# A change to a kernel

A Trainium2 kernel in raw Bass. Each change is traced through the code before it is run; then its result is given, and at the end why.

## The inputs

From the reference program:

~~~python
D_MODEL = 1024
BATCH = 1
SEQ = 256
DEPTH = 1
MIX_WIDTH = D_MODEL
HEAD_DIM = 64
SWA_Q_HEADS = 8
SWA_KV_HEADS = 2
SWA_GROUP = SWA_Q_HEADS // SWA_KV_HEADS
WINDOW = 128
BLOCK = 128
DIFF_HEADS = 4
DIFF_VDIM = 2 * HEAD_DIM
Q_BLOCK = 128
SWA_Q_COLS = SWA_Q_HEADS * HEAD_DIM
SWA_KV_COLS = SWA_KV_HEADS * HEAD_DIM
DIFF_QK_COLS = DIFF_HEADS * 2 * HEAD_DIM
DIFF_V_COLS = DIFF_HEADS * DIFF_VDIM
IN_COLS = SWA_Q_COLS + 2 * SWA_KV_COLS + 2 * DIFF_QK_COLS + DIFF_V_COLS
SWA_OUT = SWA_Q_HEADS * HEAD_DIM
DIFF_OUT = DIFF_HEADS * DIFF_VDIM
MEM_LEN = 256
CROSS_HEADS = 4
CROSS_HEAD_DIM = D_MODEL // CROSS_HEADS
D_FF = 4 * D_MODEL
ROPE_THETA = 10000.0
NORM_EPS = 1e-5
DEPTH_2 = 2
D_FF_2 = 2816
N_EVEN = (DEPTH_2 + 1) // 2
N_ODD = DEPTH_2 // 2
N_ADA = 9
EPS = 1e-6
NEG_INF = -1e30
CONV_WIDTH = 512
CONV_GROUPS = 8
CONV_TAPS = 3
MLA_HEADS = 8
MLA_NOPE = 64
MLA_ROPE = 32
MLA_V = 64
Q_LORA = 256
KV_LORA = 128
HY_IN = 3 * CONV_WIDTH + Q_LORA + KV_LORA + MLA_ROPE
def setup_inputs(seed=0):
    out = dict(first_inputs(seed))
    for name, value in second_inputs(seed + 1).items():
        if name != "x":
            out[name + "_2"] = value
    return out
def setup_inputs(seed=0):
    import zlib
    import numpy as np
    out = dict(_drawn_inputs(seed))
    spreads = {}
    factors = {'g_mix': 3.006,
     'sinks': 7.919,
     'lambda_q1': 3.711,
     'lambda_k2': 8.0,
     'g_diff': 4.324,
     'g_cross': 8.0,
     'g_mem': 8.0,
     'g_mlp': 3.185,
     'g_final': 2.747,
     'norm_g_2': 5.022,
     'final_g_2': 8.43,
     'hy_q_norm_2': 60.353,
     'hy_kv_norm_2': 64.0,
     'nsa_cmp_pe_2': 57.976,
     'nsa_gate_b_2': 64.0,
     'nsa_cmp_w1_2': 3.115}
    for name, (base, spread) in spreads.items():
        noise = np.random.default_rng([zlib.crc32(name.encode()), seed]).standard_normal(out[name].shape)
        drawn = base * np.exp(spread * noise) if base else spread * noise
        out[name] = __import__('jax').numpy.asarray(drawn.astype(out[name].dtype))
    for name, factor in factors.items():
        out[name] = (out[name] * factor).astype(out[name].dtype)
    return out
~~~

## The kernel

This version passes the check below. Parts that the changes do not touch are left out, as marked.

~~~python
import itertools
import math
from contextlib import ExitStack
import numpy as np
import concourse.bass as bass
from concourse import mybir
F32 = mybir.dt.float32
F32R = mybir.dt.float32r
I32 = mybir.dt.int32
ALU = mybir.AluOpType
ACT = mybir.ActivationFunctionType
AX = mybir.AxisListType
P = 128
S = 256
NT = S // P
D = 1024
# ... lines 17 to 22 left out
UNIT = 2048
RING = 3
WIDE = RING + 1
# ... lines 26 to 44 left out
        self.who = []
# ... lines 46 to 49 left out
        return sum(engine in w for w in self.who[:n + 1])
# ... lines 51 to 56 left out
class Plan:
    def __init__(self, A):
        self.A = A
        self.T, self.U = Turns(), Turns()
# ... lines 61 to 63 left out
        self.wide = False
# ... lines 65 to 68 left out
        self.groups = []
# ... lines 70 to 90 left out
        self.last_fill = None
# ... lines 92 to 96 left out
        self.keys_turned = []
# ... lines 98 to 100 left out
        self.slots.append(dict(n=WIDE if self.wide else RING, zc=self.zc_left))
# ... lines 102 to 105 left out
    def place_splits(self):
        last, zc = [None] * WIDE, None
        for u, s in enumerate(self.slots):
# ... lines 109 to 112 left out
            zc = s["zc"] or zc
# ... lines 114 to 123 left out
    def stage(self, kind, **kw):
        kw["kind"] = kind
        self.stages.append(kw)
        return kw
# ... lines 128 to 132 left out
        inner, self.stages = self.stages, outer
        return [("stage", st) for st in inner]
    def linear(self, w, K, N, dst, name, chunk0=0, side=None, tables=False, flush=None, lhs="a",
               blocks=None, inner=None, wide=None):
        kcs = K // P
        out, n_unit = [], 0
        head = self.edge_open is not None
# ... lines 140 to 143 left out
        for c0, w_, to in blocks:
# ... lines 145 to 148 left out
            for k0 in range(0, kcs, per):
                new, done = not whole or c0 == 0, k0 + per == kcs and (not whole or c0 + w_ == N)
                a0, a1 = (0, N) if whole else (c0, c0 + w_)
                if n_unit == wide:
                    self.wide = False
                if new:
                    u = self.unit(lambda j, k0=k0, a0=a0, a1=a1, per=per: wv[:, k0:k0 + per, a0:a1], per, a1 - a0)
                if head and not out and k0 == per:
                    post = self.edge_post(u)
                splits = self.tick(u - 1) if new and not (head and n_unit == 0) else []
                if k0 + per < kcs:
                    self.mark_w(u)
                else:
                    self.last_fill = fills[-1]
# ... lines 163 to 170 stand in the diff
                    ev.append(("tables", {}))
                if inner and n_unit in inner:
                    ev += self.nested(inner[n_unit])
                parts.append(dict(u=u, k0=k0, per=per, ev=ev, splits=splits, off=c0 - a0,
                                  width=a1 - a0, end=k0 + per == kcs))
                n_unit += 1
            out.append((c0, w_, parts, fills, to, post))
        return self.stage("linear", blocks=out, dst=dst, chunk0=chunk0, name=name, left=left, side=side, lhs=lhs)
    def out_begin(self, w, gate=None, k0=0):
        wv = w.rearrange("(k p) n -> p k n", p=P)
        last = self.groups[-1]["g"]
        return dict(w=wv, gate=gate, k0=k0, banks=[2 * ((last + 1 + nb) % 2) for nb in range(2)],
                    taken=[last - 1 + nb for nb in range(2)])
    def out_unit(self, o, k0, nb):
        return self.unit(lambda j: o["w"][:, k0:k0 + 4, 512 * nb:512 * nb + 512], 4, 512)
    def out_first(self, o, nb, tts=(0, 1)):
# ... lines 187 to 192 left out
    def out_rest(self, o):
        k0 = 4 - o["k0"]
# ... lines 195 to 199 left out
        ev = [self.ada_unit() for nb in range(2)]
# ... lines 201 to 205 left out
        return dict(acc0=acc0, low=low, host=host, banks=[[o["banks"][nb] + tt for nb in range(2)] for tt in range(NT)], gate=o["gate"])
    def edge(self, acc, scale=None, shift=None, eps=1e-6, mod=None, rescale=False, last=False):
        st = dict(acc=acc, scale=scale, shift=shift, eps=eps, mod=mod, last=last)
# ... lines 209 to 233 left out
        for who in "AD":
# ... lines 235 to 250 left out
        st, self.edge_open = self.edge_open, None
        st["turns"].append(self.rounds(2, ["D", "A"]))
        return dict(kind="edge_post", edge=st, splits=self.tick(b - 2, b + 1))
# ... lines 254 to 256 left out
        st = dict(n=n, src=src, width=width, scale=scale, shift=shift, chunk0=chunk0, eps=eps, to=to,
                  turn=len(self.T.who), need=self.last_fill)
        for who in "AD":
            self.n_squares[who] += 1
        self.n_rstd += 2
        st.update(squares=dict(self.n_squares), rstd=[self.n_rstd - 1, self.n_rstd])
# ... lines 263 to 265 left out
        for who in "AD":
# ... lines 267 to 269 left out
    def norm_turn(self, st, col0=0, width=None, **to):
        st = dict(st, col0=col0, width=width or st["width"], lo0=self.norm_rounds, hi0=self.n_hi, **to)
# ... lines 272 to 277 left out
        self.stage("norm_turn", **st)
        return st
    def norm_split(self, st):
        self.stage("norm_split", **st)
    def gate(self, layer, m):
        self.n_gates += 1
        self.ada_needed(layer, m)
        last = max(self.ada_done[layer, 2 * m + i] for i in range(2))
# ... lines 286 to 292 stand in the diff
        for c in range(c0, c0 + 4):
            self.left[c] = ("T", r[(c - c0) // 2])
        self.stage("o_T", chunk0=c0, rounds=r, ready=ready, n=n)
    def o_turn_tiles(self, c0, ready, n=None):
        r = self.rounds(2, "AD")
        for c in range(c0, c0 + 4):
            self.left[c] = ("tile", r)
        self.stage("o_T", chunk0=c0, rounds=r, ready=ready, n=n, tiles=True)
# ... lines 301 to 304 left out
    def ada_unit(self):
        out = []
        for m in list(self.ada_open):
            m["age"] += 1
            out += self.ada_step(m)
        latest = self.ada_open[-1] if self.ada_open else None
        if self.ada_todo and self.ada_room >= 6 and (latest is None or latest["age"] >= self.ada_every[self.ada_n % 2]):
            out += self.ada_start()
        self.ada_room -= 1
        return out
# ... lines 315 to 343 left out
    def mlp(self, kind, w_up, w_down, n, hb, gate, name):
# ... lines 345 to 347 left out
        ups, downs = (4, 4), ((2, 2) if kind == "relu2" else (2,))
# ... lines 349 to 418 left out
        return dict(acc0=acc0, low=low, host=host, banks=[[2 * tt + nb for nb in range(2)] for tt in range(NT)],
                    gate=gate and (self.n_gates, gate[2]))
# ... lines 421 to 463 left out
def make_plan(A):
# ... lines 465 to 471 left out
    def mem_stats():
        mem.append(p.norm_stats("mem", D, ("prm", G_MEM), eps=1e-5))
# ... lines 474 to 477 left out
    p.linear(A["w_in"][0], D, 2304, "z", "w_in", tables=True, inner={3: mem_stats, 4: mem_rows, 5: mem_first})
    after_in = p.last_fill
    p.norm_split(p.norm_turn(mem[0], 4, 512, to="a", chunk0=4))
# ... lines 481 to 490 stand in the diff
        diff(1)[1]()
        p.o_turn_tiles(4, "diff")
    def early(nb, *tts):
        return lambda: p.out_first(out[0], nb, tts or (0, 1))
    def diff(tt):
        return (lambda: p.stage("diff_sums", tt=tt, fill=p.groups[2 * tt + 1]["fill"]),
                lambda: p.stage("diff_scale", tt=tt))
    def last_fill():
        return p.groups[-1]["fill"]
    def first_end():
        p.o_turn_tiles(0, "U", last_fill())
        p.out_first(out[0], 1, (1,))
    def rest_then_early():
        p.o_turn(4, "U", last_fill())
        p.out_first(out[0], 1)
    attend("first", list(p.keys_turned), A["w_out"][0], None,
# ... lines 507 to 515 stand in the diff
    p.wide, p.zc_left = True, (p.groups[-1]["fill"], 0)
    p.edge(acc, ("prm", G_MLP), eps=1e-5)
    acc = p.mlp("relu2", A["w_up"][0], A["w_down"][0], N1, HB1, None, "mlp")
    for layer in range(2):
# ... lines 520 to 522 left out
        if layer == 0:
            latents = []
            def latent_stats():
                latents.append(p.norm_stats("cq", 256, ("prm", Q_NORM), to="h"))
                latents.append(p.norm_stats("ckv", 128, ("prm", KV_NORM), chunk0=2, to="h"))
            def latent_norms():
                turned = []
                for st in latents:
                    p.norm_rows(st)
                    turned.append(p.norm_turn(st))
                for st in turned:
                    p.norm_split(st)
            def ups():
                p.linear(A["hy_w_uq_2"][0], 256, 768, "z", "uq", lhs="h")
                p.linear(A["hy_w_ukv_2"][0], 128, 1024, "z768", "ukv", lhs="h", chunk0=2)
            def pack():
                p.stage("mla_pack", after=p.last_fill)
            turned = []
# ... lines 541 to 556 stand in the diff
            p.ada_until(69)
            acc = p.out_rest(out[0])
            p.wide, p.zc_left = True, (p.groups[-1]["fill"], 1)
        else:
            turned, r_cmp = [], []
            def keys():
                p.turned("k_nsa", 2, ["A", "A"])
                turned.extend(p.keys_turned)
            def rows():
                p.turned("w_nsa", 1, ["A"])
# ... lines 567 to 584 left out
            def cmp_out():
# ... lines 586 to 589 left out
            p.linear(A["nsa_w_in_2"][0], D, 1840, "z", "nsa_in", flush=5,
                     blocks=[(1024, 512, "z"), (1536, 304, "z"), (0, 512, "z"), (512, 512, "z")],
                     inner={2: keys, 3: rows, 5: hidden, 6: turn_hid, 7: cmp_out})
# ... lines 593 to 607 left out
def attention_groups(p, which):
    spec = []
    if which == "first":
        for t in range(NT):
            spec += [dict(kind="diff", t=t, h0=h, nh=4) for h in (0, 2)]
        for t in range(NT):
            spec += [dict(kind="swa", t=t, h0=h, nh=4) for h in (0, 4)]
    elif which == "cross":
        spec = [dict(kind="cross", t=t, h0=h, nh=2) for h in (0, 2) for t in range(NT)]
    elif which == "mla":
        spec = [dict(kind="mla", t=t, h0=h, nh=4) for t in range(NT) for h in (0, 4)]
    else:
        for br in (0, 1):
            spec += [dict(kind="nsa", br=br, t=t, h0=h, nh=4) for t in range(NT) for h in (0, 4, 8, 12)]
        spec += [dict(kind="cmp", t=t, h0=h, nh=8) for h in (0, 8) for t in range(NT)]
    first = len(p.groups)
    for i, g in enumerate(spec):
        g["g"] = first + i
        g["psum"] = g["kind"] in ("swa", "diff", "mla", "cross")
        p.n_taken += not g["psum"]
        g["taken"] = p.n_taken
        g["nk"] = S if g["kind"] == "cross" else (NC if g["kind"] == "cmp" else (g["t"] + 1) * P)
        nkc = 1 if g["kind"] == "cmp" else g["nk"] // P
        heads = {"diff": [0, 2], "cmp": [0, 1]}.get(g["kind"], list(range(g["nh"])))
        g["turn"] = [(h, kc) for h in heads for kc in range(nkc)]
        g["nkc"] = nkc
    p.groups += spec
    return spec
def attention_turns(p, spec, nest):
    inner = {}
    for i in range(len(spec) + 3):
        if 1 <= i <= len(spec):
            g = spec[i - 1]
            n = (len(g["turn"]) + 3) // 4
            g["rounds"] = [p.T.add("A") for k in range(n)]
            if g["kind"] in ("diff", "cmp"):
                p.mixed += 1
                g["mixed"] = p.mixed
        if 2 <= i < len(spec) + 2:
            spec[i - 2]["fill"] = p.U.add("D")
        if i in nest:
            inner[i] = [st for what, st in p.nested(nest[i])]
    return inner
def build(nc, A, out):
    p = make_plan(A)
    ctx = ExitStack()
    with ctx:
# ... lines 655 to 670 left out
        kz = sb("kz", [12, S])
# ... lines 672 to 674 left out
        gbc = sb("gbc", [D])
# ... lines 676 to 722 left out
        with nc.sbuf_tensor("zc", [P, NT, 2048], F32) as zc:
            pass
        wide = sb("wide", [2, UNIT], F32R)
# ... lines 726 to 730 left out
        ps = ctx.enter_context(nc.psum_tensor("ps", [P, 8, 512], F32))
# ... lines 732 to 743 left out
        t_ready, t_act, t_dve = sem("t_ready"), sem("t_act"), sem("t_dve")
# ... lines 745 to 766 left out
        cmp_r, cmp_rhi, cmp_rlo = sem("cmp_rows"), sem("cmp_rows_hi"), sem("cmp_rows_lo")
        gl_ready, gates_ready, stored = sem("gate_logits"), sem("gates_ready"), sem("stored")
        T, U = p.T, p.U
# ... lines 770 to 773 left out
        def wait_emptied(eng, turns, n, j=0):
            n_ = n(j if isinstance(j, int) else 2)
            for who, s in (("A", t_act if turns is T else u_act), ("D", t_dve if turns is T else u_dve)):
                if who in turns.who[n_]:
                    eng.wait_ge(s, at(j, lambda j: turns.emptied(who, n(j))))
# ... lines 779 to 805 left out
        def src_of(st):
            return {"mem": zc[:, :, 0:D], "cq": z[:, :, 1536:1792], "ckv": z[:, :, 1792:1920]}[st["src"]]
        def norm_dst(st):
# ... lines 809 to 817 stand in the diff
        def part(tt):
            return sp[:, tt, 512:1024]
        def flat(t):
# ... lines 821 to 836 left out
        def transposes(st):
            items, dst = [], []
            def pair(src, c0, to):
                items.append([(src[:, tt, c0 + k * P:c0 + (k + 1) * P], k * S + tt * P, P)
                              for k in range(2) for tt in range(NT)])
                if to is not None:
                    dst.append([(to, 0, P, 0, 512)])
            def shared_keys(c0, k0):
                items.append([(z[:, tt, c0:c0 + P], tt * P, P) for tt in range(NT)])
                dst.append([(kz[HD * (i % 2):HD * (i % 2) + HD, k0 + i:k0 + i + 1, :], HD * (i // 2), HD, 0, S)
                            for i in range(4)])
            kind = st["kind"]
            if kind == "qk1":
                for r in range(4):
                    pair(z, 256 * r + (0 if r < 2 else 256), qT[:, 2 * r:2 * r + 2, :])
                shared_keys(512, 0)
                for r in range(2):
                    pair(z, 1280 + 256 * r, None)
# ... lines 855 to 864 stand in the diff
                    items.append([(src[:, tt, (2 * r + k) * 96:(2 * r + k + 1) * 96], k * S + tt * P, P)
                                  for k in range(2) for tt in range(NT)])
                    dst.append([(to[0:96, 2 * r:2 * r + 2, :], 0, 96, 0, 512)])
            elif kind == "q_nsa":
                for r in range(2):
                    c0 = st["c0"] + 256 * r
                    pair(z, c0, qT[:, c0 // P:c0 // P + 2, :])
            elif kind == "k_nsa":
                pair(z, 1024, kz[:, 8:10, :])
# ... lines 874 to 903 left out
        def wait_hi(act, u):
# ... lines 905 to 907 left out
            if p.slots[u]["zc"]:
                fill, conv = p.slots[u]["zc"]
# ... lines 910 to 936 left out
        def _(sy):
            for tt in range(NT):
                sy.dma_start(x[:, tt], A["x"][0, tt * P:(tt + 1) * P, :]).then_inc(x_loaded[tt], 16)
            for u, (src, a, b, _) in enumerate(p.units):
                slot = u % RING
                if u == RING:
                    sy.dma_start(zc[:, :, 0:D], A["mem"][0].rearrange("(t p) d -> p t d", p=P)).then_inc(mem_loaded, 16)
# ... lines 944 to 962 left out
        def _(pe):
# ... lines 964 to 967 left out
            def turn(t, items, rows=P):
                wait_free(pe, T, lambda j: t)
# ... lines 970 to 986 left out
            def norm_turn(st):
# ... lines 988 to 995 left out
                early = range(min(2, len(st["rounds"])))
                for r in early:
                    wait_free(pe, T, lambda j: st["rounds"][r])
                    some(r, 0)
                pe.wait_ge(xn_dve, st["xn"]["D"])
                for r, t in enumerate(st["rounds"]):
                    if r not in early:
                        wait_free(pe, T, lambda j: t)
                        some(r, 0)
                    some(r, 1).then_inc(t_ready, 1)
            def edge_turns(st, tt):
                for q, (t, who, s) in enumerate(zip(st["turns"][tt], "DA", (xn_dve, xn_act))):
                    pe.wait_ge(s, st["xn"][who][tt])
# ... lines 1009 to 1016 left out
            def wait_left(st, k, tt):
# ... lines 1018 to 1022 left out
                elif kind == "tile":
                    wait_emptied(pe, T, lambda j: n[tt])
# ... lines 1025 to 1028 left out
                elif kind == "T":
                    wait_emptied(pe, T, lambda j: n)
                else:
                    pe.wait_ge(conv_done, n)
            def linear(st):
# ... lines 1034 to 1084 left out
            def ada_out(m):
                t = m["t"]
                pe.wait_ge(ada_sum, m["n"] + 1)
                wait_free(pe, T, lambda j: t)
# ... lines 1089 to 1093 left out
            def mlp(st):
                hb = st["hb"]
                def body(j):
                    for what, e, get in events(st, j):
# ... lines 1098 to 1123 left out
                        elif what == "down":
                            use(lambda j: e["u"])
                            wait_emptied(pe, T, lambda j: e["t"])
# ... lines 1127 to 1149 left out
            def turns_of(st):
# ... lines 1151 to 1160 left out
                else:
                    wait_emptied(pe, U, lambda j: st["after"])
# ... lines 1163 to 1166 left out
            def wait_taken(n):
                if p.groups[n]["psum"]:
                    pe.wait_ge(p_ready, n + 1)
                else:
                    pe.wait_ge(s_taken, p.groups[n]["taken"])
            def attend(st):
                gs = st["groups"]
                for t in st["turned"]:
                    wait_emptied(pe, T, lambda j: t)
                if st["which"] == "first":
# ... lines 1177 to 1183 stand in the diff
                    nk, t, h0, kind = g["nk"], g["t"], g["h0"], g["kind"]
                    q = slice(t * P, (t + 1) * P)
                    if kind == "cmp":
# ... lines 1187 to 1236 left out
                def values(g):
                    n, t, h0, kind, f = g["g"], g["t"], g["h0"], g["kind"], g["fill"]
                    for tr in g["rounds"]:
                        wait_emptied(pe, T, lambda j: tr)
# ... lines 1241 to 1248 left out
                    heads = [h for h, kc in g["turn"] if kc == 0]
                    for i, h in enumerate(heads):
                        if kind == "swa":
                            dv, v0, zt = HD, 640 + HD * (h0 // 4), z
                        elif kind == "diff":
                            dv, v0, zt = P, 1792 + P * (h0 + i), z
                        elif kind == "cross":
                            dv, v0, zt = S, D + S * (h0 + i), zc
                        elif kind == "mla":
                            dv, v0, zt = HD, 768 + P * (h0 + i) + HD, z
                        else:
                            dv, v0, zt = HD, D + 256 * (1 + g["br"]) + P + HD * (h0 // 8), z
                        for kc in range(g["nkc"]):
# ... lines 1262 to 1271 stand in the diff
                        turn_probs(gs[i - 1])
                    for inner in st["nest"].get(i, ()):
                        handle(inner)
# ... lines 1275 to 1285 left out
            def out_first(st):
# ... lines 1287 to 1291 left out
            def out_rest(st):
# ... lines 1293 to 1300 left out
            def cmp_hid(st):
                for kv, (u, t) in enumerate(zip(st["units"], st["rounds"])):
                    pe.wait_ge(cmp_rlo, kv + 1)
                    use(lambda j: u)
                    wait_free(pe, T, lambda j: t)
# ... lines 1306 to 1310 left out
            def cmp_turn(st):
                for kv, t in enumerate(st["rounds"]):
                    wait_emptied(pe, T, lambda j: st["hid"][kv])
                    turn(t, [(hid_rows[0:32, kv, :], 0, 32)])
            def cmp_out(st):
                for kv, t in enumerate(st["rounds"]):
                    wait_emptied(pe, T, lambda j: st["turned"][kv])
                    wait_free(pe, T, lambda j: t)
# ... lines 1319 to 1324 left out
                    last.then_inc(t_ready, 1)
            def gate(st):
                pe.wait_ge(t_dve, T.emptied("D", st["last"]))
# ... lines 1328 to 1334 stand in the diff
        def _(act):
            def rows(dst, r0, n, src):
                act.dma_start(dst[r0:r0 + n], src).then_inc(prm_loaded, 16)
# ... lines 1338 to 1378 left out
            def edge_columns(st, tt):
# ... lines 1380 to 1394 left out
                wait_emptied(act, T, lambda j: t0)
# ... lines 1396 to 1398 left out
                act.wait_ge(t_act, T.emptied("A", t1))
                edge_high(4, 4, tt)
            def edge(st):
                late, b = st.get("late", []), st.get("b")
# ... lines 1403 to 1425 left out
            def edge_post(st):
                late, b = st["edge"]["late"], st["edge"]["b"]
# ... lines 1428 to 1449 left out
            def norm_split(st):
                w = st["width"]
                for r, t in enumerate(st["rounds"]):
                    m = min(2, w // P - 2 * r)
                    wait_emptied(act, T, lambda j: t)
# ... lines 1455 to 1458 left out
            waiting = []
            def ada_ask(m=None):
                while waiting:
                    ada_load(waiting.pop(0))
                if m:
                    waiting.append(m)
            def ada_loaded_by(m):
                if any(w["n"] == m["n"] and w["h"] == m["q0"] // 4 for w in waiting):
                    ada_ask()
            def ada_load(m):
                if m["scores"]:
                    act.wait_ge(s_ready, m["scores"])
                    act.wait_ge(nlo_ready, m["norms"])
                if m["n"] and m["h"]:
                    act.wait_ge(ada_sum, m["n"])
                elif m["n"]:
                    act.wait_ge(ada_mid, (KC - 1) * (m["n"] - 1) + 5)
                h, c0 = m["h"], m["b"] * ADA_W
                wv = A["ada_w_2"][m["layer"]].rearrange("(k p) n -> p k n", p=P)
                act.dma_start(araw[h], wv[:, 4 * h:4 * h + 4, c0:c0 + ADA_W]).then_inc(ada_loaded[h], 16)
            def linear(st):
                for n0, w, parts, fills, to, post in st["blocks"]:
                    if post:
                        handle(post)
                    for part in parts:
                        if not (post and part["end"]):
                            split_hi(act, part["splits"])
                            ada_ask()
                        for tt in range(NT if part["end"] else 0):
                            if post and tt == 1:
                                split_hi(act, part["splits"])
                                ada_ask()
                            act.wait_ge(u_ready, fills[tt] + 1)
                            bank = ubank(fills[tt])[:, 0:w]
                            if to == "conv":
                                c = n0 // P + 2 * tt
                                dst, bank = zcf[:, c:c + 2, :], bank.rearrange("p (a b) -> p a b", b=S)
                            elif to == "zc":
                                dst = zc[:, tt, n0:n0 + w]
                            else:
                                off = n0 + (768 if to == "z768" else 0)
                                dst = z[:, tt, off:off + w]
                            act.activation(dst, bank, ACT.Copy).then_inc(u_act, 1)
                        for what, m in part["ev"]:
                            if what == "ada_in":
                                ada_ask(m)
                            elif what == "ada_q" and m["q0"] % 4 == 0:
                                ada_loaded_by(m)
                            elif what == "tables":
                                tables()
                            elif what == "stage":
                                handle(m)
# ... lines 1511 to 1548 left out
            def turns_of(st):
# ... lines 1550 to 1555 left out
            def o_T(st):
                if st["ready"] == "diff":
                    act.wait_ge(gdiff_ready, 1)
                for r, t in enumerate(st["rounds"]):
                    to, b = o_columns(st, r)
                    act.wait_ge(t_ready, t + 1)
                    act.activation(aT[to], tbank(t).rearrange("p (a b) -> p a b", b=b), ACT.Copy,
                                   scale=gdiff[:, 0:1] if st["ready"] == "diff" else 1.0).then_inc(t_act, 1)
            def exps(g):
                n, kind = g["g"], g["kind"]
                sb_ = n % 3
                act.wait_ge(m_ready, n + 1)
                if kind == "cmp":
                    v = probs(g)[:, 0:S].rearrange("p (h k) -> p h k", k=32)[:, :, 0:NC]
                    act.activation(v, v, ACT.Exp, scale=SWA_SCALE).then_inc(p_ready, 1)
                    return
                scale = {"cross": CROSS_SCALE, "mla": MLA_SCALE}.get(kind, SWA_SCALE)
                if kind == "swa":
                    act.activation(dsk[:, sb_, 1, :], dsk[:, sb_, 0, :], ACT.Exp)
                for h in range(g["nh"]):
                    v = probs(g)[:, h * S:h * S + g["nk"]]
                    src = sbank(n)[:, h * S:h * S + g["nk"]] if g["psum"] else v
                    ins = act.activation(v, src, ACT.Exp, bias=negm[:, sb_, h:h + 1], scale=scale,
                                         accum_out=sums[:, sb_, h:h + 1])
                ins.then_inc(p_ready, 1)
# ... lines 1581 to 1584 left out
                    act.activation(pT[:, g["g"] % 2, 4 * r:4 * r + m, :].rearrange("p a b -> p (a b)"),
                                   tbank(t)[:, 0:m * P], ACT.Copy).then_inc(t_act, 1)
# ... lines 1587 to 1594 stand in the diff
                        if i >= 3:
                            act.wait_ge(u_ready, gs[i - 3]["fill"] + 1)
                        probs_out(g)
                    for inner in st["nest"].get(i, ()):
                        handle(inner)
            def out_first(st):
                split_hi(act, st["splits"])
            def out_rest(st):
# ... lines 1603 to 1607 left out
            def conv(st):
                act.wait_ge(conv_y, 1)
                act.activation(aT[:, 0:4, :], zcf[:, 4:8, :], ACT.Copy).then_inc(conv_hi, 1)
            def cmp_rows(st):
                wait_emptied(act, T, lambda j: st["keys"])
# ... lines 1613 to 1620 left out
            def cmp_hid(st):
# ... lines 1622 to 1625 left out
            def gate(st):
                act.wait_ge(t_ready, st["t"] + 1)
                if st["n"] > 1:
                    act.wait_ge(gate_kept, 16 * (st["n"] - 1))
                act.activation(grow[0:8, :], tbank(st["t"])[0:8, 0:P], ACT.Copy).then_inc(t_act, 1)
# ... lines 1631 to 1637 stand in the diff
        @block.vector
        def _(dve):
            steps = [0]
# ... lines 1641 to 1671 left out
            def edge_gain_first(st, tt, nb):
                dve.wait_ge(gain_loaded, 16)
                dve.wait_ge(x_ready, st["added"][tt][nb])
                dve.tensor_tensor(gained(tt, nb), half(x, tt, nb), gbc[:, 512 * nb:512 * nb + 512], ALU.mult).then_inc(x_ready, 1)
# ... lines 1676 to 1720 left out
            def edge(st):
# ... lines 1722 to 1724 left out
                if st["mod"]:
                    layer, k = st["mod"]
                    dve.wait_ge(t_dve, T.emptied("D", st["mod_last"]))
# ... lines 1728 to 1738 left out
                low, ahead = st["low"]["splits"][st["low"]["skip"]:], st["low"].get("ahead")
# ... lines 1740 to 1777 left out
            def edge_post(st):
                edge = st["edge"]
                late, b = edge["late"], edge["b"]
# ... lines 1781 to 1887 left out
            def linear(st):
                jobs = []
                if st["side"] is not None:
                    dve.wait_ge(trig_ready, 1)
                    wait_emptied(dve, U, lambda j: st["side"])
                    jobs = rope_first()
                for n0, w, parts, fills, to, post in st["blocks"]:
                    if post:
                        handle(post)
                    for part in parts:
                        split_lo(dve, part["splits"])
                        for job in jobs[:2]:
                            job()
                        jobs = jobs[2:]
                        for what, m in part["ev"]:
                            if what == "ada_q":
                                ada_terms(m)
                        for what, m in part["ev"]:
                            if what == "ada_out":
                                ada_out(m)
                            elif what == "tables":
                                tables()
                            elif what == "stage":
                                handle(m)
                for job in jobs:
                    job()
            def mlp(st):
                nk = st["hb"] // P
                def body(j):
                    for what, e, get in events(st, j):
                        if what in ("up", "down") and not e.get("later"):
                            split_lo(dve, e["splits"])
                        if what == "hidT":
                            to, k0 = slice(e["tt"] * P, (e["tt"] + 1) * P), e["base"]
                            dve.wait_ge(t_act, T.emptied("A", e["t"]))
                            dve.tensor_tensor(hTl[:, k0:k0 + nk, to], tbank(e["t"])[:, 0:nk * P].rearrange("p (a b) -> p a b", b=P),
                                              hT[:, k0:k0 + nk, to].bitcast(F32), ALU.subtract).then_inc(t_dve, 1)
                        elif what == "hidP":
                            hi, lo = [t[:, 2 * e["pair"]:2 * e["pair"] + 2, :].rearrange("p a b -> p (a b)") for t in (hT, hTl)]
                            dve.wait_ge(t_act, T.emptied("A", e["t"]))
# ... lines 1928 to 1948 left out
            def turns_of(st):
# ... lines 1950 to 1955 left out
            def o_T(st):
                for r, t in enumerate(st["rounds"]):
                    to, b = o_columns(st, r)
                    bank = tbank(t).rearrange("p (a b) -> p a b", b=b)
                    dve.wait_ge(t_act, T.emptied("A", t))
# ... lines 1961 to 1966 left out
            def smax(g, prev):
                n, nh, nk, kind, t = g["g"], g["nh"], g["nk"], g["kind"], g["t"]
                b = n % 3
                dve.wait_ge(s_ready, n + 1)
                if prev is not None and not g["psum"]:
                    dve.wait_ge(t_ready, prev["rounds"][-1] + 1)
                if kind == "cmp":
                    full = probs(g)[:, 0:S]
                    link(dve.memset(full, 0.0))
                    s_ = full.rearrange("p (h k) -> p h k", k=32)[:, :, 0:NC]
                    ps_ = sbank(n)[:, 0:S].rearrange("p (h k) -> p h k", k=32)[:, :, 0:NC]
                    mask = cneg[:, t, :]
                else:
                    s_ = probs(g)[:, 0:nh * S].rearrange("p (h k) -> p h k", k=S)[:, :, 0:nk]
                    ps_ = sbank(n)[:, 0:nh * S].rearrange("p (h k) -> p h k", k=S)[:, :, 0:nk]
                    mask = causal[:, 0:S] if t else causal[:, P:S]
                if g["psum"]:
                    s_ = ps_
                else:
                    dve.tensor_tensor(s_, ps_, mask.unsqueeze(1).broadcast_to([P, nh, s_.shape[2]]),
                                      ALU.add).then_inc(s_taken, 1)
                    dve.wait_ge(s_taken, g["taken"])
                link(dve.tensor_reduce(rmax[:, b, 0:nh], s_, AX.X, ALU.max))
                if kind == "cmp":
                    dve.tensor_tensor(s_, s_, rmax[:, b, 0:nh].unsqueeze(2).broadcast_to([P, nh, NC]),
                                      ALU.subtract).then_inc(m_ready, 1)
                    return
                scale = {"cross": CROSS_SCALE, "mla": MLA_SCALE}.get(kind, SWA_SCALE)
                ins = dve.tensor_scalar(negm[:, b, 0:nh], rmax[:, b, 0:nh], -scale, None, ALU.mult)
                if kind == "swa":
                    h0 = g["h0"]
                    link(ins)
                    link(dve.tensor_tensor(negm[:, b, 0:4], negm[:, b, 0:4], nsink[:, h0:h0 + 4], ALU.min))
                    ins = dve.tensor_tensor(dsk[:, b, 0, :], sink[:, h0:h0 + 4], negm[:, b, 0:4], ALU.add)
                ins.then_inc(m_ready, 1)
            def after(g):
# ... lines 2003 to 2035 left out
            def o_out(g):
# ... lines 2037 to 2049 left out
                if kind == "cmp" or g.get("br") == 1:
# ... lines 2051 to 2053 left out
                if to is not o:
                    dve.wait_ge(u_dve, U.emptied("D", f))
                    dve.tensor_tensor(o, o, to, ALU.add).then_inc(o_stored, 1)
# ... lines 2057 to 2064 stand in the diff
                    if 1 <= i <= len(gs):
                        g = gs[i - 1]
                        if i >= 4:
                            dve.wait_ge(u_dve, U.emptied("D", gs[i - 4]["fill"]))
                        after(g)
                    for inner in st["nest"].get(i, ()):
                        handle(inner)
            def out_first(st):
                if st["nb"] == 0:
                    split_lo(dve, st["splits"])
            def out_rest(st):
                split_lo(dve, st["first"])
                split_lo(dve, st["splits"][:1])
            def diff_sums(st):
# ... lines 2079 to 2084 left out
            def diff_scale(st):
# ... lines 2086 to 2090 left out
            def conv_taps(st):
                wait_emptied(dve, U, lambda j: st["after"] - 1)
                wait_emptied(dve, U, lambda j: st["after"])
                def each(f):
                    for k in range(4):
# ... lines 2096 to 2106 stand in the diff
                dve.tensor_tensor(zcf[:, 4:8, :], zcf[:, 0:4, :], zcf[:, 8:12, :], ALU.mult).then_inc(conv_y, 1)
                dve.wait_ge(conv_hi, 1)
                dve.tensor_tensor(aTl[:, 0:4, :], zcf[:, 4:8, :], aT[:, 0:4, :].bitcast(F32), ALU.subtract).then_inc(conv_done, 1)
            def mla_pack(st):
                wait_emptied(dve, U, lambda j: st["after"])
# ... lines 2112 to 2127 left out
            def cmp_rows(st):
                wait_emptied(dve, U, lambda j: st["after"])
                dve.tensor_tensor(gates[:, :, :], z[:, :, 1792:1840], gateb[:, :].unsqueeze(1).broadcast_to([P, NT, 48]),
                                  ALU.add).then_inc(gl_ready, 1)
                wait_emptied(dve, T, lambda j: st["keys"])
# ... lines 2133 to 2147 left out
            def cmp_hid(st):
                for units in st["splits"]:
                    split_lo(dve, units)
            def cmp_turn(st):
# ... lines 2152 to 2154 left out
            def cmp_out(st):
# ... lines 2156 to 2170 left out
            def handle(st):
                if st["kind"] in table:
                    table[st["kind"]](st)
# ... lines 2174 to 2180 stand in the diff
                handle(st)
        @block.gpsimd
        def _(pool):
# ... lines 2184 to 2245 left out
            pool.dma_start(gbc[:, :], A["g_final"].partition_broadcast(P)).then_inc(gain_loaded, 16)
            def rms(st):
                n = st["n"]
                for tt, (who, squares) in enumerate((("A", ss_act), ("D", ss_dve))):
                    pool.wait_ge(squares, st["squares"][who])
# ... lines 2251 to 2279 left out
            def gate(st):
                scr = gate_rows[st["n"] - 1]
                pool.wait_ge(t_act, T.emptied("A", st["t"]))
# ... lines 2283 to 2285 left out
                pool.dma_start(gbc[:, :], scr.partition_broadcast(P)).then_inc(gbc_loaded, 16)
            def handle(st):
# ... lines 2288 to 2315 left out
                elif st["kind"] == "attend":
# ... lines 2317 to 2321 left out
                    pool.wait_ge(s_ready, st["groups"][-1]["g"] + 1)
                    g_step(pool.memset(vcb, 0.0))
                    g_step(pool.memset(kz[HD:P, 0:8:2, :], 0.0))
                    pool.memset(kz[0:HD, 1:8:2, :], 0.0).then_inc(kz_zero, 1)
# ... lines 2326 to 2339 left out
    A = {name: nc.dram_tensor("in_" + name, a.shape, mybir.dt.from_np(a.dtype), kind="ExternalInput").ap()
         for name, a in arrays.items()}
# ... lines 2342 to 2345 left out
~~~

## The check

Each version is built for the chip and then run in the instruction-level simulator with its race detector on. The run must end, and the outputs must be finite and agree with the reference within bounds. A version can fail by a data race, a semaphore race, a deadlock, NaN or inf, wrong values, a read of memory that it has not written, or a refusal by the build. The simulator fills memory that was never written with NaN and refuses most reads of bytes that still belong to an earlier tile.

## Change 1, to the kernel above

~~~diff
--- before.py
+++ after.py
@@ -163,8 +163,8 @@
                     if done:
                         self.used[u] = ("u", fills[-1] + 1)
                 ev = [] if head and n_unit == 0 else self.ada_unit()
-                if head and n_unit == 1 and flush == 3 and wide is None:
-                    ev += self.ada_unit()
+                if head and n_unit in (1, 2) and flush == 3 and wide is None:
+                    ev += self.ada_unit() + self.ada_unit()
                 if n_unit == flush:
                     ev += self.ada_flush()
                 if tables and n_unit == 4:
@@ -286,7 +286,7 @@
         self.stage("gate", last=last, t=self.T.add("A"), need=self.x_ready, n=self.n_gates, layer=layer, m=m)
     def turned(self, kind, n, who, **kw):
         r = self.rounds(n, who)
-        self.keys_turned = r[-2:]
+        self.keys_turned = r
         return self.stage(kind, rounds=r, after=self.last_fill, **kw)
     def o_turn(self, c0, ready, n=None):
         r = self.rounds(2, "AD")
@@ -481,10 +481,16 @@
     p.linear(A["w_ckv"][0], D, 2 * D, "zc", "w_ckv", side=after_in, flush=7, lhs="ha")
     p.turned("qk1", 7, ["A", "D", "A", "D", "D", "A", "D"])
     out = []
-    def attend(which, turned, w, gate, nest, k0=0):
-        groups = attention_groups(p, which)
+    heads = {}
+    def attend_head(which, turned, ahead):
+        heads[which] = dict(groups=attention_groups(p, which), ahead=ahead)
+        p.stage("attend_head", which=which, turned=list(turned), **heads[which])
+    def attend(which, turned, w, gate, nest, k0=0, late=None):
+        head = heads.get(which, dict(ahead=0))
+        groups = head.get("groups") or attention_groups(p, which)
         out[:] = [dict(p.out_begin(w, gate, k0), half=groups[len(groups) // 2 - 1])]
-        p.stage("attend", which=which, turned=turned, groups=groups, nest=attention_turns(p, groups, nest))
+        p.stage("attend", which=which, turned=turned, groups=groups, nest=attention_turns(p, groups, nest),
+                head=which in heads, ahead=head["ahead"], late=late)
     def first_half(n=None):
         return lambda: p.o_turn(0, "U" if n is None else "nsa", out[0]["half"]["fill"] if n is None else n)
     def diff_end():
@@ -507,9 +513,16 @@
            {4: diff(0)[0], 5: diff(0)[1], 6: diff(1)[0], 7: diff_end, 8: early(0), 9: early(1, 0), 10: first_end}, 4)
     p.ada_until(6)
     p.edge(p.out_rest(out[0]), ("prm", G_CROSS), eps=1e-5)
-    p.linear(A["w_cq"][0], D, D, "z", "w_cq", flush=3)
-    p.turned("qk_cross", 8, ["A", "D"] * 4)
-    attend("cross", list(p.keys_turned), A["w_co"][0], None, {4: first_half(), 5: early(0), 6: rest_then_early})
+    cross, late = [], {}
+    def cross_turn(qs, ks, who):
+        p.turned("qk_cross", len(qs) + len(ks), list(who), qs=qs, ks=ks)
+        cross.extend(p.keys_turned)
+    def cross_rest():
+        p.turned("qk_cross", 2, "D", qs=(2, 3), ks=())
+        late[2] = p.keys_turned
+    p.linear(A["w_cq"][0], D, D, "z", "w_cq", flush=3,
+             inner={1: lambda: cross_turn((), (0, 1), "AD"), 2: lambda: cross_turn((0, 1), (2, 3), "ADAD")})
+    attend("cross", cross, A["w_co"][0], None, {0: cross_rest, 4: first_half(), 5: early(0), 6: rest_then_early}, late=late)
     p.ada_every = (4,4)
     p.ada_until(65)
     acc = p.out_rest(out[0])
@@ -541,16 +554,20 @@
             def turn_q():
                 p.turned("q_mla", 4, ["A", "D"] * 2)
                 turned.extend(p.keys_turned)
-            def turn_k_taps():
                 p.turned("k_mla", 4, ["A", "D"] * 2)
                 turned.extend(p.keys_turned)
-                p.stage("conv_taps", after=p.last_fill)
+            def mla_head():
+                for i in range(2):
+                    p.stage("conv_taps", after=p.last_fill, phase=i)
+                attend_head("mla", turned, 2)
+                for i in range(2, 4):
+                    p.stage("conv_taps", after=p.last_fill, phase=i)
             def conv_last():
                 p.stage("conv", after=after_in)
                 p.left[0:4] = [("conv", 1)] * 4
             p.linear(A["hy_w_in_2"][0], D, 1952, "z", "hy_in", flush=3, wide=2,
                      blocks=[(1536, 416, "z")] + [(c0, 512, "conv") for c0 in (0, 512, 1024)],
-                     inner={1: latent_stats, 2: latent_norms, 3: ups, 4: pack, 5: turn_q, 6: turn_k_taps})
+                     inner={1: latent_stats, 2: latent_norms, 3: ups, 4: pack, 5: turn_q, 6: mla_head})
             after_in = p.last_fill
             attend("mla", turned, A["hy_w_out_2"][0], (p.n_gates + 1, 1.0),
                    {1: lambda: p.gate(layer, 5), 4: conv_last, 5: early(0), 6: rest_then_early})
@@ -809,9 +826,11 @@
             return {"cq": xn[:, :, 0:256], "ckv": xn[:, :, 256:384]}.get(st["src"], xn[:, :, :])
         zcf = zc[:, :, :].rearrange("p t (a b) -> p (t a) b", b=S)
         kfull = xn[:, :, 0:768]
-        third = {"swa": z[:, 0, 768:1792], "diff": z[:, 0, 768:1792], "mla": zc[:, 1, 1024:2048]}
+        third = {"swa": z[:, 0, 768:1792], "diff": z[:, 0, 768:1792], "mla": zc[:, 1, 1024:2048], "cross": z[:, 0, 1024:2048]}
         def probs(g):
             n = g["g"] % 3
+            if n == 2 and g.get("second"):
+                return gbc[:, :]
             return sp[:, n, :] if n < 2 else third.get(g["kind"], z[:, 0, 0:1024])
         def hid(tt):
             return sp[:, tt, 0:512]
@@ -855,10 +874,10 @@
                     dst.append([(kz[HD * c:HD * c + HD, 4 + 4 * r + c:4 + 4 * r + c + 3:2, :], HD * c, HD, 0, 512)
                                 for c in range(2)])
             elif kind == "qk_cross":
-                for r in range(4):
+                for r in st["ks"]:
+                    pair(zc, 256 * r, kz[:, 2 * r:2 * r + 2, :])
+                for r in st["qs"]:
                     pair(z, 256 * r, qT[:, 2 * r:2 * r + 2, :])
-                for r in range(4):
-                    pair(zc, 256 * r, kz[:, 2 * r:2 * r + 2, :])
             elif kind in ("q_mla", "k_mla"):
                 src, to = (z, qT) if kind == "q_mla" else (kfull, kz)
                 for r in range(4):
@@ -1177,7 +1196,10 @@
                     pe.wait_ge(masks_set, 3)
                 if st["which"] == "nsa":
                     pe.wait_ge(kz_zero, 1)
-                def scores(g):
+                def scores(i):
+                    g = gs[i]
+                    for t in (st.get("late") or {}).get(i, ()):
+                        wait_emptied(pe, T, lambda j: t)
                     n = g["g"]
                     if n >= 2:
                         wait_taken(n - 2)
@@ -1262,10 +1284,14 @@
                             last = pe.matmul(o[:, i * dv:(i + 1) * dv], pT[:, n % 2, i * g["nkc"] + kc, :],
                                              zt[:, kc, v0:v0 + dv], start=kc == 0, stop=kc == g["nkc"] - 1)
                     last.then_inc(u_ready, 1)
-                scores(gs[0])
+                if not st.get("head"):
+                    scores(0)
+                if st["kind"] == "attend_head":
+                    scores(1)
+                    return
                 for i in range(len(gs) + 3):
-                    if i + 1 < len(gs):
-                        scores(gs[i + 1])
+                    if i + 1 < len(gs) and not (i == 0 and st["head"]):
+                        scores(i + 1)
                     if 2 <= i < len(gs) + 2:
                         values(gs[i - 2])
                     if 1 <= i <= len(gs):
@@ -1328,7 +1354,7 @@
                 turn(st["t"], [(mod[:, st["layer"], 8 * st["m"]:8 * st["m"] + 8], 0, P)])
             table = dict(params=params, edge=edge, edge_post=edge_post, gate=gate, norm_turn=norm_turn, linear=linear, mlp=mlp, qk1=turns_of, qk_cross=turns_of,
                          q_mla=turns_of, k_mla=turns_of, q_nsa=turns_of, k_nsa=turns_of, w_nsa=turns_of,
-                         o_T=turns_of, attend=attend, out_first=out_first, out_rest=out_rest, cmp_hid=cmp_hid, cmp_turn=cmp_turn, cmp_out=cmp_out)
+                         o_T=turns_of, attend=attend, attend_head=attend, out_first=out_first, out_rest=out_rest, cmp_hid=cmp_hid, cmp_turn=cmp_turn, cmp_out=cmp_out)
             for st in p.stages:
                 handle(st)
         @block.scalar
@@ -1587,8 +1613,12 @@
             def attend(st):
                 gs = st["groups"]
                 act.wait_ge(t_ready, st["turned"][-1] + 1)
+                if st["kind"] == "attend_head":
+                    for g in gs[0:st["ahead"]]:
+                        exps(g)
+                    return
                 for i in range(len(gs) + 3):
-                    if i < len(gs):
+                    if st["ahead"] <= i < len(gs):
                         exps(gs[i])
                     if 1 <= i <= len(gs):
                         g = gs[i - 1]
@@ -1631,7 +1661,7 @@
             table = dict(edge=edge, edge_post=edge_post, gate=gate, norm_stats=norm_stats, norm_rows=norm_rows, norm_split=norm_split,
                          linear=linear, mlp=mlp, qk1=turns_of, qk_cross=turns_of,
                          q_mla=turns_of, k_mla=turns_of, q_nsa=turns_of, k_nsa=turns_of, w_nsa=turns_of, o_T=o_T,
-                         attend=attend, conv=conv, cmp_rows=cmp_rows, cmp_hid=cmp_hid,
+                         attend=attend, attend_head=attend, conv=conv, cmp_rows=cmp_rows, cmp_hid=cmp_hid,
                          out_first=out_first, out_rest=out_rest)
             for st in p.stages:
                 handle(st)
@@ -2057,8 +2087,12 @@
             def attend(st):
                 gs = st["groups"]
                 dve.wait_ge(t_ready, st["turned"][-1] + 1)
+                if st["kind"] == "attend_head":
+                    for g in gs[0:st["ahead"]]:
+                        smax(g, None)
+                    return
                 for i in range(len(gs) + 3):
-                    if i < len(gs):
+                    if st["ahead"] <= i < len(gs):
                         smax(gs[i], gs[i - 3] if i >= 3 else None)
                     if i >= 3:
                         o_out(gs[i - 3])
@@ -2096,11 +2130,15 @@
                         n = step(f(k, zcf[:, k, :], tmp[:, k // 2, (k % 2) * S:(k % 2 + 1) * S],
                                    [prm[:, CONV_W + 4 * t + k:CONV_W + 4 * t + k + 1] for t in range(3)]))
                     dve.wait_ge(v_done, n)
-                each(lambda k, u, t, w: dve.tensor_tensor(t, zcf[:, 4 + k, :], u, ALU.mult))
-                each(lambda k, u, t, w: dve.tensor_scalar(u, t, w[2], None, ALU.mult))
-                for i in (1, 0):
+                def tap(i):
                     each(lambda k, u, t, w: dve.scalar_tensor_tensor(u[:, 2 - i:S], t[:, 0:S - 2 + i], w[i], u[:, 2 - i:S],
                                                                      ALU.mult, ALU.add))
+                if st["phase"] == 0:
+                    each(lambda k, u, t, w: dve.tensor_tensor(t, zcf[:, 4 + k, :], u, ALU.mult))
+                elif st["phase"] == 1:
+                    each(lambda k, u, t, w: dve.tensor_scalar(u, t, w[2], None, ALU.mult))
+                else:
+                    tap(3 - st["phase"])
             def conv(st):
                 wait_emptied(dve, U, lambda j: st["after"] - 1)
                 wait_emptied(dve, U, lambda j: st["after"])
@@ -2174,7 +2212,7 @@
             table = dict(edge=edge, edge_post=edge_post, norm_stats=norm_stats, norm_rows=norm_rows, norm_split=norm_split,
                          linear=linear, mlp=mlp, qk1=turns_of, qk_cross=turns_of,
                          q_mla=turns_of, k_mla=turns_of, q_nsa=turns_of, k_nsa=turns_of, w_nsa=turns_of, o_T=o_T,
-                         attend=attend, diff_sums=diff_sums, diff_scale=diff_scale, conv=conv, conv_taps=conv_taps, out_first=out_first,
+                         attend=attend, attend_head=attend, diff_sums=diff_sums, diff_scale=diff_scale, conv=conv, conv_taps=conv_taps, out_first=out_first,
                          out_rest=out_rest, cmp_rows=cmp_rows, cmp_hid=cmp_hid,
                          cmp_turn=cmp_turn, cmp_out=cmp_out, mla_pack=mla_pack)
             for st in p.stages:
~~~

### Trace

1. Hunks in order.
- `linear`: at head units 1 and 2 with `flush == 3`, `wide is None`, two more `ada_unit()` each (unit 1 had one extra).
- `turned`: `keys_turned` becomes every round.
- `attend_head`, `attend(late=)`: new stage, fields `head`, `ahead`, `late`.
- cross: keys and half of the queries turned inside `w_cq`, the rest in nest 0.
- mla: `k_mla` moves to unit 5; unit 6 gets conv_taps 0,1, the head, conv_taps 2,3.
- `probs`: cross third slot becomes `z[:, 0, 1024:2048]`; a `second` branch onto `gbc`.
- `transposes`: `ks` first, then `qs`.
- PE/ACT/DVE `attend`: early return for the head, skipped groups afterwards. Tables gain the new kind.
- `conv_taps`: four phases.

2. Units of `w_cq`. K=1024 gives kcs=8; with 512-wide blocks and UNIT=2048, per=4, so units 0,1 make columns 0:512 and units 2,3 make 512:1024. Inner 1 turns keys 0,1 only, from zc 0:512. Inner 2 turns keys 2,3 and queries 0,1, from z 0:512. Is that z data written? `self.last_fill = fills[-1]` runs at unit 1, and unit 2 has `k0 + per < kcs`, so `after` is the block 0 fill. ACT copies tt=0 before tt=1 on its queue, and PE has `wait_emptied(pe, U, lambda j: st["after"])`. The zc keys came from earlier ACT fills of `w_ckv`. The branch before that `else` is left out.

3. Round counts. Inner 1: 2 rounds, "AD", 2 items. Inner 2: 2 keys + 2 queries = 4 rounds, "ADAD", 4 items and 4 destinations. Rest: 2 rounds, `who="D"`. Here the string has one letter for two rounds; `rounds` is left out. Other calls such as `self.rounds(2, "AD")` have matching lengths, while passing n beside the list suggests cycling. It cannot be decided from the printed lines.

4. Order of the late queries. `attention_turns` runs i=0 with `if i in nest`, so `cross_rest` adds its rounds before group rounds at i=1. It is evaluated as an argument, and `late` is the same dict, so `late[2]` exists by the time of emission. PE: scores(0); i=0: scores(1), nest 0 turns; i=1: scores(2), which waits for the late rounds. Cross groups are g=8..11: (h0=0,t0),(0,t1),(2,t0),(2,t1). Groups 8 and 9 need heads 0,1, which are qT chunks 0:4 and kz 0:4, all in the `turned` list. Group 10 needs qT 4:8, exactly `late[2]`; group 11 follows on PE.

5. Can that hang? PE scores(2) has n=10 and waits p_ready for group 8: DVE smax(g8) at i=0, ACT exps(g8) at i=0. DVE then handles the nest 0 evacuations before smax(g9). PE issues the turns without needing smax(g9), since scores(1), n=9, waits only on group 7. No cycle. The queries read z 512:1024 written by units 2,3; `after` of `cross_rest` is the final `w_cq` fill.

6. The third slot. Group 8 has 8 % 3 = 2, so its exps write the third slot at i=0, beside the late transposes. The old place z 0:1024 would destroy queries 512:1024; the new place 1024:2048 does not touch them. Does anybody still need that range? The first phase's diff values `1792 + P*..` and swa columns were read by PE before `w_cq`. ACT's write stands behind m_ready, behind s_ready, which PE raises after those matmuls. `w_cq` writes only 0:1024. z holds at least 2304 columns. The `second` key is set nowhere in the full `attention_groups`, so `gbc` stays untouched by probabilities.

7. mla units. Blocks of `hy_in`: units 0,1 z; 2,3 conv 0; 4,5 conv 512; 6,7 conv 1024. Turning `k_mla` at unit 5 comes after `pack` at unit 4. The pack waits in the turn code are left out, but the stage order pack, q, k stays. At unit 6 `last_fill` is block 512's, so zcf 0:8 is complete for the taps, as phase 0 reads `zcf[:, 4 + k, :]` and `zcf[:, k, :]`.

8. Head groups. mla is g=12..15; `ahead=2` gives 12 and 13, slots 0 and 1 of `sp`. Slot 2 (group 14, zc[:,1,1024:2048] = zcf 12:16) starts only in the main stage, and conv writes zcf 0:12, so it stays clear. PE head: `st.get("head")` is absent, so scores(0), scores(1), return. n=12 waits p_ready 11 and n=13 waits 12, both from cross. Main: i=0 skips, i=1 does scores(2). Every group is scored once: 0,1 | 2,3. ACT and DVE: `st["ahead"] <= i` gives 2,3. No duplicate or missing m_ready and p_ready.

9. PSUM. Score slots alternate, and `out_begin` uses banks 0 to 3. Was the mlp accumulator there emptied? `hy_in` depends on the edge that consumed it, and the edge's turns precede unit 6 on PE. Linear fills use `ubank`.

10. Does the conv scratch collide? `tmp` is read in phases 2 and 3 while ACT may write `sp`. Where `tmp` lives is left out. The tap order itself holds: phase 0 product, phase 1 w[2], phase 2 `tap(1)`, phase 3 `tap(0)`, each ending in `dve.wait_ge(v_done, n)`. This equals the old `(1, 0)` loop.

11. Does the head hang ACT or DVE? DVE: taps, smax 12, smax 13, taps. ACT: exps wait m_ready, then unit 7 copies. PE waits for neither before unit 7's splits, which both reach. `m["scores"]` in `ada_load` is set in left-out lines; a value counting the early groups would be trouble, but that is not shown.

12. Extra ada steps. DVE takes all `ada_q` of a part before any `ada_out`; ACT loads on `ada_loaded_by`. Three `ada_unit()` calls in one part are new; `ada_step` is left out. Unit 3 still flushes.

13. Pool. The kz zeroing still waits `s_ready` of the last group of its attend, 16 for mla, so the early scores do not release it early.

14. Weighing. No printed line breaks. Open are the one-letter `who`, the place of `tmp`, and the denser ada events. The riskiest new access is group 8's ACT write into z 1024:2048 beside the late transposes, closed by `"cross": z[:, 0, 1024:2048]` being disjoint from 512:1024. The expectation is a pass.

Verdict before the run: it passes the check (chance of passing: 70 in 100).

### Result

The version passed the check. It also gave the right result on a Trainium2 chip.

## Why change 1 passed

A near version failed with a data race:

~~~text
PsumBankConflict: PSUM bank conflict (core 0): DVE READ(ps) and the earlier Activation READ(ps) both use PSUM bank 7, partitions 0-31, and nothing orders them: the earlier instruction is Activation instruction #173 and engine DVE is only synchronized with Activation instructions through #172.
Prior Instruction I-9252 : ACT Activation wait:S[t_ready]>=42 out=[dt.float32@kz_set:[[3072, 128], [1, 512]]] in=[dt.float32@ps_set+3584:[[4096, 128], [1, 512]], 0, 1, 0] func=ActivationFunctionType.Copy  update:S[t_act]++1
[cut]
~~~

From that version to this one:

~~~diff
--- before.py
+++ after.py
@@ -516,8 +516,8 @@
     cross, late = [], {}
     def cross_turn(qs, ks, who):
-        p.turned("qk_cross", len(qs) + len(ks), who, qs=qs, ks=ks)
+        p.turned("qk_cross", len(qs) + len(ks), list(who), qs=qs, ks=ks)
         cross.extend(p.keys_turned)
     def cross_rest():
-        p.turned("qk_cross", 2, "DD", qs=(2, 3), ks=())
+        p.turned("qk_cross", 2, "D", qs=(2, 3), ks=())
         late[2] = p.keys_turned
     p.linear(A["w_cq"][0], D, D, "z", "w_cq", flush=3,
@@ -1492,10 +1492,4 @@
                 if any(w["n"] == m["n"] and w["h"] == m["q0"] // 4 for w in waiting):
                     ada_ask()
-            waiting = []
-            def ada_ask(m=None):
-                while waiting:
-                    ada_load(waiting.pop(0))
-                if m:
-                    waiting.append(m)
             def ada_load(m):
                 if m["scores"]:
~~~

The easiest place to break is the `who` argument of the new `cross_turn`. The code decides it: a string names the engines of every round, a list one entry per round. `return sum(engine in w for w in self.who[:n + 1])` tests membership, and for `self.rounds(2, "AD")` both ACT and DVE walk all rounds of `o_T`. `list(who)` turns "AD" into one ACT round and one DVE round.

The near version passed `who` itself, so both engines owned each round. Its message shows this: ACT copies bank 7 into kz at offset 0, which fits `kz[:, 2 * r:2 * r + 2, :]` with r=0, so likely the first key turn, and a DVE read of the same bank has nothing ordering it. The skill page on PSUM says two engines on one bank and quadrant collide, reads against reads included. In `o_T` the same string is safe because DVE first does `dve.wait_ge(t_act, T.emptied("A", t))`. The evacuation bodies of `qk_cross` are left out; the message shows no such order there.

`"D"` against `"DD"` changes nothing, since membership is equal. The removed second `waiting` and `ada_ask` only repeat the definitions that stand before `ada_loaded_by`, so they change nothing either. Group 8 writes inside z 1024:2048 while the late queries lie in 512:1024, and `late[2]` makes scores(2) wait.

The trace in hindsight. The forecast was right. Steps 4 and 5, with `late[2]`, recount correctly, and so does step 6 on group 8 in slot 2 and the disjoint z range. Step 6 is false in "The old place z 0:1024 would destroy queries 512:1024": cross groups have `nh=2`, and `exps` writes `probs(g)[:, h * S:h * S + g["nk"]]`, which is 512 columns, so at the old place it would have written z 0:512 only, which the late transposes do not read. Step 3 is false in "It cannot be decided from the printed lines": `engine in w` and the two `o_T` loops show that a string applies to every round, so "D" means DVE drains both. Its "suggests cycling" is false too, for the same reason. `list(who)` in `cross_turn`, the line that mattered, was never examined. The result settles the doubts about one-letter `who`, the place of `tmp` and the denser ada events for this version; steps 10, 11 and 12 rested on left-out lines there.

To carry over. When a change passes an engine assignment through a helper, check whether a string there means one engine per round or all its engines in every round, and, if two engines drain one PSUM bank, which wait orders their reads.
